# RMSNorm pipeline with a deeper ring of squares and all three group sums issued first, plus buffer placement, a top-k split constant and renames

A Trainium2 kernel in raw Bass, reviewed for correctness before it was run.

## The reference

~~~python
import functools
import jax, jax.numpy as jnp
from jax import lax
import numpy as np
D_MODEL = 1024
BATCH = 1
SEQ = 1024
DEPTH = 2
DEC_BATCH = 8
DEC_SEQ = 16
PAST_LEN = 2048
CHUNK = 64
N_MIXERS = 2
N_HGRN_LAYERS = (DEPTH + 1) // 2
N_DSA_LAYERS = DEPTH // 2
EPS = 1e-6
HG_HEADS = 8
HG_KDIM = 128
HG_VDIM = D_MODEL // HG_HEADS
HG_FDIM = HG_HEADS * HG_KDIM
HG_IN = 2 * HG_FDIM + 2 * D_MODEL
REC_BLOCK = 32
N_HEADS = 16
HEAD_DIM = D_MODEL // N_HEADS
N_KV_HEADS = 4
N_GROUPS = N_HEADS // N_KV_HEADS
IDX_HEADS = 8
IDX_DIM = 64
TOPK_MAX = 256
Q_BLOCK = 64
ROPE_THETA = 500000.0
DSA_IN = N_HEADS * HEAD_DIM + 2 * N_KV_HEADS * HEAD_DIM + IDX_HEADS * IDX_DIM + IDX_DIM + IDX_HEADS
D_FF = 2816
CONV_W = 3
kernel_name = 'hybrid_hgrn2_dsa_stream_step'
F32 = jnp.float32
def rms_norm(x, g):
    xf = x.astype(F32)
    y = xf * lax.rsqrt(jnp.mean(xf * xf, axis=-1, keepdims=True) + EPS)
    return (y * g.astype(F32)).astype(x.dtype)
def layer_norm(x, w, b):
    xf = x.astype(F32)
    mu = jnp.mean(xf, axis=-1, keepdims=True)
    var = jnp.mean(jnp.square(xf - mu), axis=-1, keepdims=True)
    return ((xf - mu) * lax.rsqrt(var + EPS) * w.astype(F32) + b.astype(F32)).astype(x.dtype)
def partial_rope(x, pos):
    rot = x.shape[-1] // 4
    half = rot // 2
    inv_freq = ROPE_THETA ** (-jnp.arange(half, dtype=F32) / half)
    ang = pos.astype(F32)[:, None] * inv_freq[None, :]
    cos = jnp.cos(ang)[:, None, :]
    sin = jnp.sin(ang)[:, None, :]
    xf = x.astype(F32)
    x1, x2, rest = xf[..., :half], xf[..., half:rot], xf[..., rot:]
    out = jnp.concatenate([x1 * cos - x2 * sin, x2 * cos + x1 * sin, rest], axis=-1)
    return out.astype(x.dtype)
def hgrn_recurrence(S0, q, k, v, logf, block):
    B, T, H, K = q.shape
    V = v.shape[-1]
    n = T // block
    def to_blocks(a):
        return a.reshape(B, n, block, H, a.shape[-1]).transpose(1, 0, 3, 2, 4)
    tri = jnp.tril(jnp.ones((block, block), dtype=bool))
    def step(S, xs):
        qb, kb, vb, gb = xs
        G = jnp.cumsum(gb, axis=2)
        diff = G[:, :, :, None, :] - G[:, :, None, :, :]
        decay = jnp.exp(jnp.where(tri[:, :, None], diff, -jnp.inf))
        A = jnp.einsum('bhtk,bhsk,bhtsk->bhts', qb, kb, decay)
        o = jnp.einsum('bhts,bhsv->bhtv', A, vb) + jnp.einsum('bhtk,bhkv->bhtv', qb * jnp.exp(G), S)
        G_last = G[:, :, -1:, :]
        S_new = jnp.exp(G_last[:, :, 0, :])[..., None] * S + jnp.einsum(
            'bhsk,bhsv->bhkv', kb * jnp.exp(G_last - G), vb)
        return S_new, o
    S, o = lax.scan(step, S0, (to_blocks(q), to_blocks(k), to_blocks(v), to_blocks(logf)))
    o = o.transpose(1, 0, 3, 2, 4).reshape(B, T, H, V)
    return o, S
def hgrn_mixer(h, S0, w_in, lb, norm_g, w_out):
    B, T, _ = h.shape
    proj = h @ w_in
    q = proj[..., :HG_FDIM].astype(F32)
    f = proj[..., HG_FDIM:2 * HG_FDIM].astype(F32)
    i = proj[..., 2 * HG_FDIM:2 * HG_FDIM + D_MODEL].astype(F32)
    g = proj[..., 2 * HG_FDIM + D_MODEL:].astype(F32)
    fg = lb + (1.0 - lb) * jax.nn.sigmoid(f)
    q = jax.nn.silu(q).reshape(B, T, HG_HEADS, HG_KDIM)
    k = (1.0 - fg).reshape(B, T, HG_HEADS, HG_KDIM)
    logf = jnp.log(fg).reshape(B, T, HG_HEADS, HG_KDIM)
    v = i.reshape(B, T, HG_HEADS, HG_VDIM)
    block = REC_BLOCK if T % REC_BLOCK == 0 else T
    o, S = hgrn_recurrence(S0.astype(F32), q, k, v, logf, block)
    o = rms_norm(o, norm_g) * jax.nn.silu(g).reshape(B, T, HG_HEADS, HG_VDIM)
    out = o.reshape(B, T, D_MODEL).astype(h.dtype) @ w_out
    return out, S.astype(h.dtype)
def dsa_attention(q, k_all, v_all, qi, ki_all, w_idx, q_pos, n_sel):
    B, T = q.shape[:2]
    L = k_all.shape[1]
    blk = Q_BLOCK if T % Q_BLOCK == 0 else T
    n = T // blk
    key_chunk = jnp.arange(L) // CHUNK
    scale = HEAD_DIM ** -0.5
    def blocks(a):
        return a.reshape((B, n, blk) + a.shape[2:]).swapaxes(0, 1)
    def one_block(xs):
        qb, qib, wb, pb = xs
        admissible = key_chunk[None, :] <= (pb // CHUNK)[:, None]
        dots = jnp.einsum('bthd,bsd->bths', qib, ki_all, preferred_element_type=F32)
        score = jnp.einsum('bth,bths->bts', wb.astype(F32), jax.nn.relu(dots))
        score = jnp.where(admissible[None], score, -jnp.inf)
        sel_val, sel_idx = lax.top_k(score, n_sel)
        valid = sel_val > -jnp.inf
        kg = jax.vmap(lambda kb, ib: kb[ib])(k_all, sel_idx)
        vg = jax.vmap(lambda vb, ib: vb[ib])(v_all, sel_idx)
        qg = qb.reshape(B, blk, N_KV_HEADS, N_GROUPS, HEAD_DIM)
        logits = jnp.einsum('btkgd,btskd->btkgs', qg, kg, preferred_element_type=F32) * scale
        logits = jnp.where(valid[:, :, None, None, :], logits, -jnp.inf)
        p = jax.nn.softmax(logits, axis=-1).astype(vg.dtype)
        o = jnp.einsum('btkgs,btskd->btkgd', p, vg)
        return o.reshape(B, blk, N_HEADS * HEAD_DIM)
    out = lax.map(one_block, (blocks(q), blocks(qi), blocks(w_idx), q_pos.reshape(n, blk)))
    return out.swapaxes(0, 1).reshape(B, T, N_HEADS * HEAD_DIM)
def dsa_mixer(h, k_cache, v_cache, ki_cache, w_in, kln_w, kln_b, w_out):
    B, T, _ = h.shape
    past = k_cache.shape[1]
    pos = past + jnp.arange(T)
    o1 = N_HEADS * HEAD_DIM
    o2 = o1 + N_KV_HEADS * HEAD_DIM
    o3 = o2 + N_KV_HEADS * HEAD_DIM
    o4 = o3 + IDX_HEADS * IDX_DIM
    o5 = o4 + IDX_DIM
    proj = h @ w_in
    q = partial_rope(proj[..., :o1].reshape(B, T, N_HEADS, HEAD_DIM), pos)
    k = partial_rope(proj[..., o1:o2].reshape(B, T, N_KV_HEADS, HEAD_DIM), pos)
    v = proj[..., o2:o3].reshape(B, T, N_KV_HEADS, HEAD_DIM)
    qi = partial_rope(proj[..., o3:o4].reshape(B, T, IDX_HEADS, IDX_DIM), pos)
    ki = layer_norm(proj[..., o4:o5], kln_w, kln_b)
    ki = partial_rope(ki[:, :, None, :], pos)[:, :, 0, :]
    wi = proj[..., o5:] * (IDX_HEADS * IDX_DIM) ** -0.5
    k_all = jnp.concatenate([k_cache.astype(k.dtype), k], axis=1)
    v_all = jnp.concatenate([v_cache.astype(v.dtype), v], axis=1)
    ki_all = jnp.concatenate([ki_cache.astype(ki.dtype), ki], axis=1)
    n_sel = min(TOPK_MAX, (past + T) // 4)
    o = dsa_attention(q, k_all, v_all, qi, ki_all, wi, pos, n_sel)
    return o @ w_out, k, v, ki
def conv_ffn(h, state, w_in, conv_w, conv_b, w_down):
    T = h.shape[1]
    gu = h @ w_in
    a, u = gu[..., :D_FF], gu[..., D_FF:]
    a_ext = jnp.concatenate([state.astype(a.dtype), a], axis=1)
    c = conv_b
    for j in range(CONV_W):
        c = c + a_ext[:, j:j + T] * conv_w[j]
    y = (jax.nn.silu(c) * u) @ w_down
    return y, a_ext[:, -(CONV_W - 1):]
def trunk(x, hg_state, conv_state, k_cache, v_cache, ki_cache,
          norm_mix, norm_ffn, norm_final, hg_w_in, hg_lb, hg_norm, hg_w_out,
          ds_w_in, ds_kln_w, ds_kln_b, ds_w_out, ffn_w_in, ffn_conv_w, ffn_conv_b, ffn_w_down):
    lower_bounds = jnp.cumsum(jax.nn.softmax(hg_lb.astype(F32), axis=0), axis=0)
    new_hg, new_conv, new_k, new_v, new_ki = [], [], [], [], []
    for i in range(DEPTH):
        j = i // N_MIXERS
        h = rms_norm(x, norm_mix[i])
        if i % N_MIXERS == 0:
            out, S = hgrn_mixer(h, hg_state[j], hg_w_in[j], lower_bounds[j], hg_norm[j], hg_w_out[j])
            new_hg.append(S)
        else:
            out, k, v, ki = dsa_mixer(h, k_cache[j], v_cache[j], ki_cache[j],
                                      ds_w_in[j], ds_kln_w[j], ds_kln_b[j], ds_w_out[j])
            new_k.append(k)
            new_v.append(v)
            new_ki.append(ki)
        x = x + out
        h = rms_norm(x, norm_ffn[i])
        out, cs = conv_ffn(h, conv_state[i], ffn_w_in[i], ffn_conv_w[i], ffn_conv_b[i], ffn_w_down[i])
        new_conv.append(cs)
        x = x + out
    y = rms_norm(x, norm_final)
    return (y, jnp.stack(new_hg), jnp.stack(new_conv),
            jnp.stack(new_k), jnp.stack(new_v), jnp.stack(new_ki))
def setup_inputs(seed: int = 0) -> dict:
    key = jax.random.key(seed)
    ks = jax.random.split(key, 22)
    def nrm(k, shape, scale):
        return jax.random.normal(k, shape, F32) * scale
    return {
        'x_prompt': nrm(ks[0], (BATCH, SEQ, D_MODEL), 1.0),
        'x_sample': nrm(ks[1], (DEC_BATCH, DEC_SEQ, D_MODEL), 1.0),
        'cache_k': nrm(ks[2], (N_DSA_LAYERS, DEC_BATCH, PAST_LEN, N_KV_HEADS, HEAD_DIM), 1.0),
        'cache_v': nrm(ks[3], (N_DSA_LAYERS, DEC_BATCH, PAST_LEN, N_KV_HEADS, HEAD_DIM), 1.0),
        'cache_kidx': nrm(ks[4], (N_DSA_LAYERS, DEC_BATCH, PAST_LEN, IDX_DIM), 1.0),
        'state_hgrn': nrm(ks[5], (N_HGRN_LAYERS, DEC_BATCH, HG_HEADS, HG_KDIM, HG_VDIM), 0.5),
        'state_conv': nrm(ks[6], (DEPTH, DEC_BATCH, CONV_W - 1, D_FF), 1.0),
        'norm_mix': 1.0 + nrm(ks[7], (DEPTH, D_MODEL), 0.02),
        'norm_ffn': 1.0 + nrm(ks[8], (DEPTH, D_MODEL), 0.02),
        'norm_final': 1.0 + nrm(ks[9], (D_MODEL,), 0.02),
        'hg_w_in': nrm(ks[10], (N_HGRN_LAYERS, D_MODEL, HG_IN), D_MODEL ** -0.5),
        'hg_lb': nrm(ks[11], (N_HGRN_LAYERS + 1, HG_FDIM), 0.1),
        'hg_norm': 1.0 + nrm(ks[12], (N_HGRN_LAYERS, HG_VDIM), 0.02),
        'hg_w_out': nrm(ks[13], (N_HGRN_LAYERS, D_MODEL, D_MODEL), D_MODEL ** -0.5),
        'ds_w_in': nrm(ks[14], (N_DSA_LAYERS, D_MODEL, DSA_IN), D_MODEL ** -0.5),
        'ds_kln_w': 1.0 + nrm(ks[15], (N_DSA_LAYERS, IDX_DIM), 0.02),
        'ds_kln_b': nrm(ks[16], (N_DSA_LAYERS, IDX_DIM), 0.02),
        'ds_w_out': nrm(ks[17], (N_DSA_LAYERS, N_HEADS * HEAD_DIM, D_MODEL), (N_HEADS * HEAD_DIM) ** -0.5),
        'ffn_w_in': nrm(ks[18], (DEPTH, D_MODEL, 2 * D_FF), D_MODEL ** -0.5),
        'ffn_conv_w': nrm(ks[19], (DEPTH, CONV_W, D_FF), CONV_W ** -0.5),
        'ffn_conv_b': nrm(ks[20], (DEPTH, D_FF), 0.02),
        'ffn_w_down': nrm(ks[21], (DEPTH, D_FF, D_MODEL), D_FF ** -0.5),
    }
def reference(x_prompt, x_sample, cache_k, cache_v, cache_kidx, state_hgrn, state_conv,
              norm_mix, norm_ffn, norm_final, hg_w_in, hg_lb, hg_norm, hg_w_out,
              ds_w_in, ds_kln_w, ds_kln_b, ds_w_out, ffn_w_in, ffn_conv_w, ffn_conv_b, ffn_w_down):
    run = functools.partial(
        trunk, norm_mix=norm_mix, norm_ffn=norm_ffn, norm_final=norm_final,
        hg_w_in=hg_w_in, hg_lb=hg_lb, hg_norm=hg_norm, hg_w_out=hg_w_out,
        ds_w_in=ds_w_in, ds_kln_w=ds_kln_w, ds_kln_b=ds_kln_b, ds_w_out=ds_w_out,
        ffn_w_in=ffn_w_in, ffn_conv_w=ffn_conv_w, ffn_conv_b=ffn_conv_b, ffn_w_down=ffn_w_down)
    b = x_prompt.shape[0]
    dt = x_prompt.dtype
    hg0 = jnp.zeros((N_HGRN_LAYERS, b, HG_HEADS, HG_KDIM, HG_VDIM), dt)
    conv0 = jnp.zeros((DEPTH, b, CONV_W - 1, D_FF), dt)
    k0 = jnp.zeros((N_DSA_LAYERS, b, 0, N_KV_HEADS, HEAD_DIM), dt)
    v0 = jnp.zeros((N_DSA_LAYERS, b, 0, N_KV_HEADS, HEAD_DIM), dt)
    ki0 = jnp.zeros((N_DSA_LAYERS, b, 0, IDX_DIM), dt)
    y_prompt, hg_p, conv_p, k_p, v_p, ki_p = run(x_prompt, hg0, conv0, k0, v0, ki0)
    y_sample, hg_s, conv_s, k_s, v_s, ki_s = run(x_sample, state_hgrn, state_conv, cache_k, cache_v, cache_kidx)
    return (y_prompt, y_sample, k_p, v_p, ki_p, hg_p, conv_p, k_s, v_s, ki_s, hg_s, conv_s)
_drawn_inputs = setup_inputs
def setup_inputs(seed=0):
    import zlib
    import numpy as np
    out = dict(_drawn_inputs(seed))
    spreads = {}
    factors = {'norm_final': 23.023,
     'hg_norm': 10.926,
     'ds_kln_w': 26.891,
     'ffn_conv_b': 3.391,
     'norm_ffn': 2.706,
     'ds_kln_b': 21.051,
     'cache_k': 5.077,
     'cache_v': 3.984,
     'cache_kidx': 4.284,
     'ds_w_out': 3.069}
    for name, (base, spread) in spreads.items():
        noise = np.random.default_rng([zlib.crc32(name.encode()), seed]).standard_normal(out[name].shape)
        drawn = base * np.exp(spread * noise) if base else spread * noise
        out[name] = __import__('jax').numpy.asarray(drawn.astype(out[name].dtype))
    for name, factor in factors.items():
        out[name] = (out[name] * factor).astype(out[name].dtype)
    return out
~~~

## The kernel before

This version passed the check below.

Parts that the change does not touch are left out, as marked.

~~~python
from contextlib import ExitStack
import numpy as np
import concourse.bass as bass
from concourse import mybir
ALU = mybir.AluOpType
ACT = mybir.ActivationFunctionType
AX = mybir.AxisListType
F32 = mybir.dt.float32
F32R = mybir.dt.float32r
BF16 = mybir.dt.bfloat16
P = 128
EPS = 1e-6
D = 1024
KB = D // P
T_PROMPT = 1024
DEC_B = 8
DEC_T = 16
T_SAMPLE = DEC_B * DEC_T
T = T_PROMPT + T_SAMPLE
NT = T // P
PT = NT - 1
G = 3
GT = T // G
SLAB = KB * P
PAST = 2048
HEADS = 8
CH = 64
NC = T_PROMPT // CH
SB = 16
NS = CH // SB
NCH = NC + DEC_B
CLAMP = 1e18
D_FF = 2816
FB = D_FF // P
CONV_W = 3
BANK = 512
NEG = -1e30
# ... lines 38 to 44 left out
class Space:
    def __init__(self, nc, at, end):
        self.nc, self.at, self.end = nc, at, end
    def take(self, name, shape, dtype=F32, at=None):
        size = int(np.prod(shape[1:])) * (2 if dtype == BF16 else 4)
        size = (size + 31) // 32 * 32
        if at is None:
            at = self.at
            self.at += size
            assert self.at <= self.end, (name, self.at - self.end)
        t = self.nc.alloc_sbuf_tensor_at(name, list(shape), dtype, offset=at)
        t_at[name] = at
        return t
t_at = {}
class Norm:
    R = 3
    def __init__(self, env, x, gain, ones, h_hi, h_lo, sq, std, t, banks, x_in=None):
        self.x, self.gain, self.ones, self.h_hi, self.h_lo = x, gain, ones, h_hi, h_lo
        self.x_in = x_in
        self.sq, self.std, self.t, self.banks = sq, std, t, banks
        self.squared, self.summed, self.rooted, self.scaled, self.hi_done, self.lo_done = env["norm_sems"]
        self.blocks, self.groups = env["norms"] * G * KB, env["norms"] * G
        env["norms"] += 1
    def square(self, act, g, kb):
        u = g * KB + kb
        if self.x_in and kb == 0:
            act.wait_ge(self.x_in[g], 16)
        if u >= self.R:
            act.wait_ge(self.summed, self.blocks + u - self.R + 1)
        act.activation(self.sq[:, u % self.R], self.x[:, kb, g * GT:(g + 1) * GT], ACT.Square).then_inc(self.squared, 1)
    def root(self, act, g):
        act.wait_ge(self.summed, self.blocks + (g + 1) * KB)
        act.activation(self.std[:, g], self.banks[g][:, 0:GT], ACT.Sqrt, bias=EPS).then_inc(self.rooted, 1)
    def high(self, act, g, kb):
        u = g * KB + kb
        act.wait_ge(self.scaled, self.blocks + u + 1)
        act.activation(self.h_hi[:, kb, g * GT:(g + 1) * GT], self.t[:, u % self.R], ACT.Copy).then_inc(self.hi_done, 1)
    def wait_group(self, eng, g):
        eng.wait_ge(self.lo_done, self.blocks + (g + 1) * KB)
    def on_scalar(self, act, between):
        for kb in range(KB):
            self.square(act, 0, kb)
        for g in range(G):
            self.root(act, g)
            for kb in range(KB):
                self.high(act, g, kb)
                if g + 1 < G:
                    self.square(act, g + 1, kb)
            if g == 0:
                between()
    def on_tensor(self, pe, g):
        for kb in range(KB):
            u = g * KB + kb
            pe.wait_ge(self.squared, self.blocks + u + 1)
            pe.matmul(self.banks[g][:, 0:GT], self.ones[:, :], self.sq[:, u % self.R], start=kb == 0,
                      stop=kb == KB - 1).then_inc(self.summed, 1)
    def on_vector(self, dve, between):
        for g in range(G):
            dve.wait_ge(self.rooted, self.groups + g + 1)
            dve.reciprocal(self.std[:, g], self.std[:, g])
            dve.drain()
            for kb in range(KB):
                u = g * KB + kb
                if u >= self.R:
                    dve.wait_ge(self.lo_done, self.blocks + u - self.R + 1)
                dve.scalar_tensor_tensor(self.t[:, u % self.R], self.x[:, kb, g * GT:(g + 1) * GT], self.gain[:, kb:kb + 1],
                                         self.std[:, g], ALU.mult, ALU.mult).then_inc(self.scaled, 1)
            if g == 0:
                between()
    def on_pool(self, pool):
        for u in range(G * KB):
            g, kb = divmod(u, KB)
            pool.wait_ge(self.hi_done, self.blocks + u + 1)
            pool.tensor_tensor(self.h_lo[:, kb, g * GT:(g + 1) * GT], self.t[:, u % self.R],
                               self.h_hi[:, kb, g * GT:(g + 1) * GT].bitcast(F32), ALU.subtract).then_inc(self.lo_done, 1)
class Slabs:
    def __init__(self, nc, sem, tag, weights, first, n, ring, raw, hi, lo, tick):
        self.weights, self.first, self.n, self.ring = weights, first, n, ring
        self.raw, self.hi, self.lo, self.tick = raw, hi, lo, tick
        self.loaded = [sem(f"{tag}_loaded{k}") for k in range(2)]
# ... lines 125 to 127 left out
    def load_all(self, sp):
        for s in range(2):
            sp.dma_start(self.raw[:, s], self.weights[self.first + s]).then_inc(self.loaded[s], 16)
        with sp.Fori(1, self.n // 2) as m:
            for par in range(2):
                hold(sp, self.lo_done, m * 2 + par - 1, self.tick["sp"])
                sp.dma_start(self.raw[:, par], self.weights[m * 2 + (self.first + par)]).then_inc(self.loaded[par], 16)
        if self.n % 2:
            s = self.n - 1
            sp.wait_ge(self.lo_done, s - 1)
            sp.dma_start(self.raw[:, 0], self.weights[self.first + s]).then_inc(self.loaded[0], 16)
    def split_hi(self, act, s, half, slot, par, used):
        hold(act, self.loaded[par], (half + 1) * 16, self.tick["act"])
# ... lines 141 to 160 left out
def hgrn_phase(nc, env, x):
# ... lines 162 to 171 left out
    k_end = take("hg_k_end", [P, T])
    k_endT = take("hg_k_endT", [P, NT, P])
    turn_rows = k_endT[:, :, :].rearrange("p t c -> p (t c)")
    vals = take("hg_v", [P, NT, P])
# ... lines 176 to 178 left out
    k_mid = take("hg_k_mid", [P, NC * SB * NS * (NS + 1) // 2])
    states = take("hg_states", [P, NC, P], at=t_at["hg_k_mid"])
    k_mids = take("hg_k_mids", [P, T_SAMPLE])
    v_own = take("hg_v_own", [P, DEC_B, P])
    s_new = take("hg_s_new", [P, DEC_B, P], at=t_at["hg_v_own"])
    s_old = take("hg_s_old", [P, DEC_B, P])
    o_hi, o_lo = take("hg_o_hi", [P, T], F32R), take("hg_o_lo", [P, T], F32R)
    o_work = take("hg_o_work", [P, T], at=t_at["hg_o_lo"])[:, :]
    keep = take("hg_keep", [P, T], BF16)
    e_end = take("hg_e_end", [P, NCH])
    tri, own = take("hg_tri", [P, CH]), take("hg_own", [P, P])
    own_b = take("hg_own_b", [P, DEC_B])
    lbs = take("hg_lbs", [P, 2, HEADS, 1])
    small = take("hg_small", [P, KB + 1])
    lb_t = take("hg_lb_t", [P, 2, HEADS, 1])
    sq = take("hg_sq", [P, Norm.R, GT], at=t_at["hg_k_endT"])
    std = take("hg_std", [P, G, GT], at=t_at["hg_o_hi"])
    nt = take("hg_nt", [P, Norm.R, GT], at=t_at["hg_o_lo"])
    with ExitStack() as ctx:
        lin = [ctx.enter_context(nc.psum_tensor(f"hg_lin{g}", [P, BANK], F32)) for g in range(G)]
        rb = [ctx.enter_context(nc.psum_tensor(f"hg_rec{g}", [P, BANK], F32)) for g in range(5)]
        W = Slabs(nc, sem, "hg", io["weights"], 0, 40, 2, raw, w_hi, w_lo, tick)
        N = Norm(env, x, small, const["ones"], h_hi, h_lo, sq, std, nt, lin, env["x_in"])
        consts_in = sem("hg_consts_in")
        lb_ready = sem("hg_lb_ready")
# ... lines 204 to 214 left out
        gated = sem("hg_gated")
        block = ctx.enter_context(nc.Block())
        def k_at(i):
            return NC * SB * i * (i + 1) // 2
# ... lines 219 to 497 left out
                body(h, par0)
            over_bodies(dve, body_)
            dve.drain()
        @block.tensor
        def _(pe):
            tk = tick["pe"]
            ident = const["ident"]
            N.on_tensor(pe, 0)
            N.on_tensor(pe, 1)
            def body(h, par0):
                r = h - 1
                has_out = body_slabs(h)
                first = units_before(h)
                if has(h, 1, 9):
                    hold(pe, f_dve, r * 4 + 4, tk)
                    hold(pe, q_dve, r * 2 + 2, tk)
                    if has(h, 2, 9):
                        hold(pe, n_dve, r * 2 - 1, tk)
                    for t in range(NT):
                        i = pe.transpose(rb[t // 4][:, t % 4 * P:(t % 4 + 1) * P], k_end[:, t * P:(t + 1) * P], ident[:, :])
                    i.then_inc(turned, 1)
                    for c in range(NC):
                        rows, col = c % 2 * CH, c // 2 * CH
                        for i_ in range(NS):
                            n = SB * (i_ + 1)
                            at = k_at(i_) + c * n
                            pe.matmul(rb[3][rows:rows + n, col + i_ * SB:col + (i_ + 1) * SB], k_mid[:, at:at + n],
                                      q_mid[:, c * CH + i_ * SB:c * CH + (i_ + 1) * SB], start=True, stop=True)
                    pe.matmul(rb[4][:, 0:P], k_mids[:, :], q_mid[:, T_PROMPT:T], start=True, stop=True).then_inc(att_done, 1)
# ... lines 527 to 549 left out
                if has(h, 0, 8):
                    hold(pe, W.lo_done, slab_no(h, 0) + 1, tk)
                    for g in range(G):
                        if isinstance(h, int) and h == 0:
                            N.wait_group(pe, g)
                        elif isinstance(h, int) and h == 1:
                            pe.wait_ge(act_evac, 12 - 2 + g)
                        else:
                            hold(pe, dve_evac, (h - 1) * 24 - 2 + g, tk)
                        W.block(pe, lin[g][:, 0:GT], pars(par0, h, 0), h_hi, h_lo, g).then_inc(W.units, 1)
                        if isinstance(h, int) and h == 0 and g == 0:
                            N.on_tensor(pe, 2)
                if has(h, 1, 9):
                    hold(pe, chained, r * 2 + 1, tk)
                    pe.matmul(rb[0][:, :], k_endT[:, NT - 1, :], v_own[:, 4:8, :].rearrange("p b v -> p (b v)"),
                              start=True, stop=True).then_inc(ds_done, 1)
                    for c in range(NC):
                        rows = slice(c % 2 * CH, (c % 2 + 1) * CH)
                        out = rb[1 + c % 2][:, c // 2 * CH:(c // 2 + 1) * CH]
                        pe.matmul(out, vals[rows, c // 2, :], attT[rows, c // 2 * CH:(c // 2 + 1) * CH], start=True, stop=c == 0)
                        if c:
                            pe.matmul(out, states[:, c - 1, :], q_dec[:, c * CH:(c + 1) * CH], start=False, stop=True)
                    pe.matmul(rb[3][:, 0:P], vals[:, NT - 1, :], attTs[:, :], start=True, stop=False)
                    hold(pe, s_in, (r + 1) * 16, tk)
                    for b in range(DEC_B):
                        i = pe.matmul(rb[3][:, b * DEC_T:(b + 1) * DEC_T], s_old[:, b, :],
                                      q_dec[:, T_PROMPT + b * DEC_T:T_PROMPT + (b + 1) * DEC_T], start=False, stop=b == DEC_B - 1)
                    i.then_inc(o_done, 1)
                if has(h, 0, 8):
# ... lines 579 to 606 left out
def ffn_phase(nc, env, x, layer):
    io, const, sem, tick = env["io"], env["const"], env["sem"], env["tick"]
    tag = f"ff{layer}"
    sp_ = Space(nc, env["free"], env["end"])
    def take(name, shape, dtype=F32, at=None):
        return sp_.take(tag + name, shape, dtype, None if at is None else t_at[tag + at])
    RING = 3
    h_hi, h_lo = take("h_hi", [P, KB, T], F32R), take("h_lo", [P, KB, T], F32R)
    raw = take("raw", [P, 2, SLAB])
    w_hi, w_lo = take("w_hi", [P, RING, SLAB], F32R), take("w_lo", [P, RING, SLAB], F32R)
    W_EXT = CONV_W - 1
    SEQ_EXT = DEC_T + W_EXT
    ext_cols = W_EXT + T_PROMPT + DEC_B * SEQ_EXT
    a_ext = take("a_ext", [P, 2, ext_cols])
    conv = take("conv", [P, 2, T])
    y = take("y", [P, T])
    y_hi, y_lo = take("y_hi", [P, 4, T], F32R), take("y_lo", [P, 4, T], F32R)
    state = take("state", [P, FB, DEC_B, W_EXT])
    ends = take("ends", [P, FB, (1 + DEC_B) * W_EXT])
    conv_p = take("conv_p", [P, FB, CONV_W + 1])
    gain = take("gain", [P, KB])
    sq = take("sq", [P, Norm.R, GT], at="a_ext")
    std = take("std", [P, G, GT], at="conv")
    nt = take("nt", [P, Norm.R, GT], at="y")
    CHUNKS = FB // 2
    SLABS = 2 * FB + FB
    with ExitStack() as ctx:
        lin = [ctx.enter_context(nc.psum_tensor(f"{tag}lin{g}", [P, BANK], F32)) for g in range(2 * G)]
        W = Slabs(nc, sem, tag, io["weights"], env["ffn_first"][layer], SLABS, RING, raw, w_hi, w_lo, tick)
        N = Norm(env, x, gain, const["ones"], h_hi, h_lo, sq, std, nt, lin)
        consts_in = sem(tag + "_consts_in")
        a_out = sem(tag + "_a_out")
# ... lines 639 to 646 left out
        out_done = sem(tag + "_out_done")
        block = ctx.enter_context(nc.Block())
        def units_before(c):
            return 0 if isinstance(c, int) and c == 0 else c * 36 - 24
# ... lines 651 to 682 left out
        def _(pool):
            tk = tick["pool"]
            N.on_pool(pool)
            pool.wait_ge(consts_in, 48)
            pool.wait_ge(N.squared, N.blocks + G * KB)
            pool.wait_ge(N.summed, N.blocks + G * KB)
            for i in range(2):
                pool.memset(a_ext[:, i, 0:W_EXT], 0.0)
# ... lines 691 to 710 left out
        def _(act):
# ... lines 712 to 729 left out
            def silu(c, j):
                hold(act, conv_done, c * 2 + j + 1, tk)
                act.activation(conv[:, j], conv[:, j], ACT.Silu).then_inc(silu_done, 1)
            def y_high(c, par, j):
                hold(act, u_out, (c * 2 + j) * 3 + 3, tk)
# ... lines 735 to 754 left out
        def _(dve):
# ... lines 756 to 790 left out
            def y_low(c, par, j):
                hold(dve, y_split, c * 2 + j + 1, tk)
                dve.tensor_tensor(y_lo[:, 2 * par + j], y[:, :], y_hi[:, 2 * par + j].bitcast(F32), ALU.subtract).then_inc(y_done, 1)
            def body(c, par):
                end = isinstance(c, int) and c == CHUNKS
# ... lines 796 to 809 left out
                if not (isinstance(c, int) and c == 0):
                    first = units_before(c) + (0 if end else 12)
                    dve.drain()
                    for n in range(KB * G):
                        nb, g = divmod(n, G)
                        hold(dve, W.units, first + n + 1, tk)
                        xs = x[:, nb, g * GT:(g + 1) * GT]
                        dve.tensor_tensor(xs, xs, lin[n % 6][:, 0:GT], ALU.add).then_inc(down_out, 1)
            over_chunks(dve, body)
            dve.drain()
        @block.tensor
        def _(pe):
            tk = tick["pe"]
            N.on_tensor(pe, 0)
            N.on_tensor(pe, 1)
            def body(c, par):
                start, end = (isinstance(c, int) and c == v for v in (0, CHUNKS))
                if not end:
                    for k in range(4):
                        j, up = divmod(k, 2)
                        hold(pe, W.lo_done, slab_base(c) + k + 1, tk)
                        for g in range(G):
                            if k == 0 and start:
                                N.wait_group(pe, g)
                            elif k >= 2 or (isinstance(c, int) and c == 1):
                                hold(pe, u_out if up else a_out, (c * 2 + j - 1) * 3 + g + 1, tk)
                            elif not start:
                                hold(pe, down_out, (c - 2) * 24 + 19 + 3 * up + g, tk)
                            W.block(pe, lin[3 * up + g][:, 0:GT], slot(c, k), h_hi, h_lo, g).then_inc(W.units, 1)
                            if k == 0 and start and g == 0:
                                N.on_tensor(pe, 2)
                if not start:
                    k0 = 0 if end else 4
                    hold(pe, W.lo_done, slab_base(c) + k0 + 2, tk)
                    hold(pe, y_done, c * 2, tk)
                    for n in range(KB * G):
                        nb, g = divmod(n, G)
                        if n < 6 and not end:
                            hold(pe, u_out if n >= 3 else a_out, c * 6 + 3 + n % 3 + 1, tk)
                        else:
                            hold(pe, down_out, (c - 1) * 24 + n - 5, tk)
                        for j in range(2):
                            src = 2 * (1 - par) + j
                            i = W.product(pe, lin[n % 6][:, 0:GT], slot(c, k0 + j), nb * P, y_hi[:, src, g * GT:(g + 1) * GT],
                                          y_lo[:, src, g * GT:(g + 1) * GT], j == 0, j == 1)
                        i.then_inc(W.units, 1)
            over_chunks(pe, body)
HEAD_D = 64
N_HEADS = 16
N_KV = 4
GROUP = N_HEADS // N_KV
QB = N_HEADS // 2
IDX_H = 8
IDX_B = IDX_H // 2
ROT = HEAD_D // 4
TOPK = 256
CHUNK = 64
THETA = 500000.0
S_KEYS = PAST + DEC_T
A_KEYS = PAST + T_SAMPLE
TAKEN = -3e38
BARRED = -1e38
DSA_PROJ = IDX_B + 1 + 1 + 2 + 2 + QB
KI_SLAB, WI_SLAB, K_SLAB, V_SLAB, Q_SLAB = IDX_B, IDX_B + 1, IDX_B + 2, IDX_B + 4, IDX_B + 6
# ... lines 874 to 893 left out
def dsa_constants():
    pos = np.concatenate([np.arange(T_PROMPT), np.tile(PAST + np.arange(DEC_T), DEC_B)]).astype(np.float32)
# ... lines 896 to 910 left out
def dsa_space(nc, env):
    sp_ = Space(nc, env["free"], env["end"])
    env["k"] = sp_.take("at_k", [P, 2, T])
    env["v"] = sp_.take("at_v", [P, NT, N_KV * HEAD_D])
    env["ki"] = sp_.take("at_ki", [P, T])
    env["wi"] = sp_.take("at_wi", [P, NT, IDX_H])
    env["at_free"] = sp_.at
def project_phase(nc, env, x):
    dsa_space(nc, env)
    io, const, sem, tick = env["io"], env["const"], env["sem"], env["tick"]
    k_sb, v_sb, ki, wi = env["k"], env["v"], env["ki"], env["wi"]
    take = Space(nc, env["at_free"], env["end"]).take
    h_hi, h_lo = take("pj_h_hi", [P, KB, T], F32R), take("pj_h_lo", [P, KB, T], F32R)
    raw = take("pj_raw", [P, 2, SLAB])
    w_hi, w_lo = take("pj_w_hi", [P, 2, SLAB], F32R), take("pj_w_lo", [P, 2, SLAB], F32R)
    rows = take("pj_rows", [P, 2, T])
    swapped = take("pj_swapped", [P, T])
    roped = take("pj_roped", [P, 2, T])
    cos, sin = take("pj_cos", [P, T]), take("pj_sin", [P, T])
    ln = take("pj_ln", [P, 2])
    gain = take("pj_gain", [P, KB])
    sq = take("pj_sq", [P, Norm.R, GT], at=t_at["pj_roped"])
    std = take("pj_std", [P, G, GT], at=t_at["pj_swapped"])
    nt = take("pj_nt", [P, Norm.R, GT], at=t_at["pj_roped"] + 4 * T)
    WI_SCALE = float(np.float32((IDX_H * HEAD_D) ** -0.5))
    SWAP = list(range(ROT // 2, ROT)) + list(range(ROT // 2)) + list(range(ROT, 32))
    with ExitStack() as ctx:
        lin = [ctx.enter_context(nc.psum_tensor(f"pj_lin{g}", [P, BANK], F32)) for g in range(G)]
        lnb = [ctx.enter_context(nc.psum_tensor(f"pj_ln{g}", [P, BANK], F32)) for g in range(G)]
        W = Slabs(nc, sem, "pj", io["weights"], HG_SLABS + FFN_SLABS, DSA_PROJ, 2, raw, w_hi, w_lo, tick)
        N = Norm(env, x, gain, const["ones"], h_hi, h_lo, sq, std, nt, lin)
# ... lines 942 to 947 left out
        tok_set, tok_turned = sem("pj_tok_set"), sem("pj_tok_turned")
        block = ctx.enter_context(nc.Block())
        FIRST_Q = IDX_B + 3
        @block.sync
# ... lines 952 to 976 left out
        def _(act):
# ... lines 978 to 991 left out
            for s in range(Q_SLAB):
# ... lines 993 to 995 left out
                elif s == WI_SLAB:
# ... lines 997 to 1001 left out
                    act.wait_ge(ln_dve, 1)
                    act.activation(swapped[:, :], rows[:, 0, :], ACT.Square).then_inc(ln_act, 1)
                    act.wait_ge(ln_pe, 2)
                    for g in range(G):
# ... lines 1006 to 1070 left out
            lo(last + 1, 1)
            for par in range(2):
                rope_rows(last + par, 0, 1 - par, roped[:, par, :], par, 16 * (IDX_B + QB - 2) // 2)
            dve.drain()
        @block.tensor
        def _(pe):
            tk = tick["pe"]
            N.on_tensor(pe, 0)
            N.on_tensor(pe, 1)
            def project(s, par):
                hold(pe, W.lo_done, s + 1, tk)
                for g in range(G):
                    if isinstance(s, int) and s == 0:
                        N.wait_group(pe, g)
                    hold(pe, evac, (s - 1) * 3 + g + 1, tk)
                    W.block(pe, lin[g][:, 0:GT], par, h_hi, h_lo, g).then_inc(W.units, 1)
                    if isinstance(s, int) and s == 0 and g == 0:
                        N.on_tensor(pe, 2)
            def turn(n, buf):
                for g in range(G):
                    pe.wait_ge(tok_set, 3 * n + g + 1)
                    for tile in range(3 * g, 3 * g + 3):
                        i = pe.transpose(lin[g][:, (tile - 3 * g) * P:(tile - 3 * g + 1) * P], rows[:, buf, tile * P:(tile + 1) * P],
                                         const["ident"][:, :])
                    i.then_inc(tok_turned, 1)
            def ln_mean(src):
                for g in range(G):
# ... lines 1098 to 1112 left out
            with pe.Fori(0, QB // 2) as m:
                for par in range(2):
                    project(m * 2 + (Q_SLAB + par), par)
def mask_at(tile):
    return P * tile * (tile + 1) // 2
FIRST_TOP = TOPK // P
EARLY_TOP = range(FIRST_TOP, FIRST_TOP + 2)
LATE_TOP = range(FIRST_TOP + 2, PT)
STEPS = 2 * TOPK // 8
LATE_STEPS_EARLY = 16
def score_at(tile):
    return mask_at(tile) - mask_at(FIRST_TOP)
def top_step(dve, top, scores, taking):
    for n, score in enumerate(scores):
        if taking:
            dve.match_replace(score, top[:, n, :], score, TAKEN)
        else:
            dve.max(top[:, n, :], score)
    dve.drain()
def mask_from(dve, mask, score):
    return dve.tensor_scalar(mask, score, TAKEN * 0.7, NEG, ALU.is_gt, ALU.mult)
def select_phase(nc, env, x):
    io, sem, tick = env["io"], env["sem"], env["tick"]
    ki, wi = env["ki"], env["wi"]
    sp_ = Space(nc, env["at_free"], env["end"])
    take = sp_.take
    mask_p, mask_s = take("mask_p", [P, mask_at(PT)], BF16), take("mask_s", [P, A_KEYS], BF16)
    env["mask_p"], env["mask_s"] = mask_p, mask_s
    env["o_t"] = take("o_t", [P, QB, T])
    env["o_end"] = sp_.at
    score_p, score_s = take("score_p", [P, score_at(PT)]), take("score_s", [P, S_KEYS])
    top, tail, other = take("se_top", [P, 2, 8]), take("se_tail", [P, DEC_T]), take("se_other", [P, DEC_B])
    env["score_p"], env["score_s"], env["top"], env["tail"], env["other"] = score_p, score_s, top, tail, other
    env["scores_end"] = sp_.at
    qi = take("se_qi", [P, IDX_B, T])
    qi_b = take("se_qi_b", [P, DEC_B, IDX_B, DEC_T])
# ... lines 1149 to 1162 left out
    NCHK = len(chunks)
    units = [(b, c) for b in range(DEC_B) for c in range(NCHK)]
    with ExitStack() as ctx:
        bank = [ctx.enter_context(nc.psum_tensor(f"se_bank{n}", [P, BANK], F32)) for n in range(8)]
# ... lines 1167 to 1190 left out
        def _(pe):
# ... lines 1192 to 1213 left out
            def head_sum(u):
# ... lines 1215 to 1217 left out
                pe.matmul(acc[c][:, 0:n], w_sel[:, b, :], relu_s[:, u % 3, 0:n], start=b == 0, stop=b == DEC_B - 1)\
                    .then_inc(summed, 1)
            for u, (b, c) in enumerate(units):
                a, e = chunks[c]
# ... lines 1222 to 1235 left out
        def _(act):
# ... lines 1237 to 1250 left out
            for u, (b, c) in enumerate(units):
                n = chunks[c][1] - chunks[c][0]
                act.wait_ge(dots_done, u + 1)
                if u >= 3:
                    act.wait_ge(summed, u - 2)
                act.activation(relu_s[:, u % 3, 0:n], dots[u % 3][:, 0:n], ACT.Relu).then_inc(relu_done, 1)
            act.wait_ge(summed, len(units))
            for c, (a, e) in enumerate(chunks):
                i = act.activation(score_s[:, a:e], acc[c][:, 0:e - a], ACT.Copy)
# ... lines 1260 to 1314 left out
def attend_prompt_phase(nc, env, x):
# ... lines 1316 to 1339 left out
    with ExitStack() as ctx:
        bank = [ctx.enter_context(nc.psum_tensor(f"ap_bank{n}", [P, BANK], F32)) for n in range(8)]
# ... lines 1342 to 1363 left out
        def _(pe):
            def scores(n, half):
                t, j = blocks[n]
                rows = slice(half * HEAD_D, (half + 1) * HEAD_D)
# ... lines 1368 to 1377 left out
            def turn(n, half):
# ... lines 1379 to 1384 left out
                i.then_inc(turned, 1)
            def values(n, half):
                t, j = blocks[n]
                pe.wait_ge(turned_out, 2 * n + half + 1)
# ... lines 1389 to 1452 left out
        def _(dve):
            def take_top(first, end):
                for r in range(first, end):
                    ts = tops[row_of[r]]
# ... lines 1457 to 1500 left out
def attend_sample_phase(nc, env, x):
# ... lines 1502 to 1510 left out
    NCHK = len(chunks)
# ... lines 1512 to 1515 left out
    UNITS = 2 * DEC_B
    with ExitStack() as ctx:
        bank = [ctx.enter_context(nc.psum_tensor(f"as_bank{n}", [P, BANK], F32)) for n in range(8)]
# ... lines 1519 to 1527 left out
        def _(sp):
# ... lines 1529 to 1531 left out
            def load(b, par):
# ... lines 1533 to 1538 left out
                if not (isinstance(b, int) and b < 2):
                    hold(sp, pv_done, b * 2 - 2, tk)
                sp.dma_start(vals[:, par], io["cache_v"][b]).then_inc(vals_in[par], 16)
            load(0, 0)
            load(1, 1)
# ... lines 1544 to 1552 left out
                    pool.tensor_copy(q_u[:, p], q[:, GROUP * p:GROUP * (p + 1), :].rearrange("p g (b t) -> p g b t", t=DEC_T)[:, :, b, :])\
                        .then_inc(q_set, 1)
            put_q(0)
            with pool.Fori(1, DEC_B) as b:
                put_q(b)
        @block.tensor
        def _(pe):
            tk = tick["pe"]
            pe.wait_ge(consts_in, 32)
            def scores(u, b, p, half_b, c):
                a, e = chunks[c]
                if c == 0:
                    hold(pe, q_set, u + 1, tk)
                    hold(pe, keys_in[p], (b + 1) * 16, tk)
                hold(pe, read, (u - 1) * NCHK + c + 1, tk)
                out = qk[c]
                pe.matmul(out[:, 0:e - a], rows_of[:, b, :], mask_s[:, a:e], start=True, stop=False)
                for half in range(2):
                    rows = slice(half * HEAD_D, (half + 1) * HEAD_D)
                    rhs = keys[rows, p, a:e] if c < NCHK - 1 else k_sb[rows, p, T_PROMPT:T]
                    i = pe.matmul(out[rows, 0:e - a], q_u[rows, p].rearrange("p g t -> p (g t)"), rhs, start=False, stop=True)
                i.then_inc(qk_done, 1)
            def turn(u, p, c):
                if c == 0:
                    hold(pe, exped, u + 1, tk)
                hold(pe, turned_out, u * NCHK + c - 1, tk)
                lo, hi = tiles[c]
                for n in range(lo, hi):
                    i = pe.transpose(tr[(c + p * NCHK) % 2][:, (n - lo) * P:(n - lo + 1) * P], probs[:, p, n * P:(n + 1) * P], const["ident"][:, :])
                i.then_inc(turned, 1)
            def values(u, b, p, par, half_b):
                hold(pe, turned_out, (u + 1) * NCHK, tk)
                if p == 0:
                    hold(pe, vals_in[par], (half_b + 1) * 16, tk)
                hold(pe, o_copied, u, tk)
                n = PAST // P
                for c in range(n + 1):
                    rhs = vals[:, par, c, p * P:(p + 1) * P] if c < n else v_sb[:, NT - 1, p * P:(p + 1) * P]
                    i = pe.matmul(ob[:, 0:P], probs_t[:, c * P:(c + 1) * P], rhs, start=c == 0, stop=c == n)
                i.then_inc(pv_done, 1)
            def turn_o(u):
                hold(pe, o_out, u + 1, tk)
                pe.transpose(ob[:, P:2 * P], o[:, :], const["ident"][:, :]).then_inc(o_turned, 1)
            def body(b, par, half_b, first=False):
                for p in range(2):
                    u = b * 2 + p
                    for c in range(NCHK):
                        scores(u, b, p, half_b, c)
                        if not (first and p == 0):
                            turn(u - 1, 1 - p, c)
                    if not (first and p == 0):
                        if p == 0:
                            values(u - 1, b - 1, 1, 1 - par, None)
                        else:
                            values(u - 1, b, 0, par, half_b)
                        turn_o(u - 1)
            body(0, 0, 0, True)
            body(1, 1, 0)
            with pe.Fori(1, DEC_B // 2) as m:
                body(m * 2, 0, m)
                body(m * 2 + 1, 1, m)
            for c in range(NCHK):
                turn(UNITS - 1, 1, c)
            values(UNITS - 1, DEC_B - 1, 1, 1, None)
            turn_o(UNITS - 1)
        @block.scalar
        def _(act):
# ... lines 1620 to 1623 left out
            def copy(u, p, c):
# ... lines 1625 to 1628 left out
                act.activation(probs_t[:, a:e], tr[(c + p * NCHK) % 2][:, 0:e - a], ACT.Copy).then_inc(turned_out, 1)
            def body(b, first=False):
                for p in range(2):
                    u = b * 2 + p
# ... lines 1633 to 1642 left out
        def _(dve):
# ... lines 1644 to 1655 left out
            def outputs(u, b, p):
# ... lines 1657 to 1668 left out
                i.then_inc(o_copied, 1)
            def body(b, first=False):
                for p in range(2):
                    maxima(b * 2 + p, p)
# ... lines 1673 to 1679 left out
def attend_out_phase(nc, env, x):
# ... lines 1681 to 1687 left out
    with ExitStack() as ctx:
        lin = [ctx.enter_context(nc.psum_tensor(f"ao_lin{g}", [P, BANK], F32)) for g in range(G)]
        W = Slabs(nc, sem, "ao", io["weights"], HG_SLABS + FFN_SLABS + DSA_PROJ, KB, 2, raw, w_hi, w_lo, tick)
# ... lines 1691 to 1730 left out
def final_phase(nc, env, x):
# ... lines 1732 to 1737 left out
    with ExitStack() as ctx:
        bank = [ctx.enter_context(nc.psum_tensor(f"fn_bank{g}", [P, BANK], F32)) for g in range(G)]
# ... lines 1740 to 1751 left out
        def _(act):
            for g in range(G):
                for kb in range(KB):
                    if g:
                        act.wait_ge(summed, (g - 1) * KB + kb + 1)
                    act.activation(sq[:, kb], x[:, kb, g * GT:(g + 1) * GT], ACT.Square).then_inc(squared, 1)
                act.wait_ge(summed, (g + 1) * KB)
                act.activation(std[:, g], bank[g][:, 0:GT], ACT.Sqrt, bias=EPS).then_inc(rooted, 1)
        @block.tensor
        def _(pe):
            for u in range(G * KB):
                pe.wait_ge(squared, u + 1)
                pe.matmul(bank[u // KB][:, 0:GT], const["ones"][:, :], sq[:, u % KB], start=u % KB == 0,
                          stop=u % KB == KB - 1).then_inc(summed, 1)
        @block.vector
        def _(dve):
# ... lines 1768 to 1778 left out
FFN_SLABS = 3 * FB
HG_SLABS = 5 * HEADS
# ... lines 1781 to 1829 left out
OUTS = {
# ... lines 1831 to 1840 left out
    sp.dma_start(x[:, :, cols], io["x"][:, :, cols]).then_inc(x_in[g], 16)
def program(nc, io, phases=None):
    io["q_t"] = nc.dram_tensor("q_t", (QB, P, T), F32, kind="Internal").ap()
    io["qi_t"] = nc.dram_tensor("qi_t", (IDX_B, P, T), F32, kind="Internal").ap()
    with ExitStack() as ctx:
        sem = lambda name: ctx.enter_context(nc.semaphore(name))
        tick = dict.fromkeys(("pe", "act", "dve", "pool", "sp"), sem("tick"))
        end = nc.sbuf_usable_end // 32 * 32
        free = (nc.sbuf_base + 31) // 32 * 32
        arena = ctx.enter_context(nc.sbuf_tensor("arena", [P, (end - free) // 4 - 16], F32))
        sp_ = Space(nc, free, end)
        x = sp_.take("x", [P, KB, T])
        const = {n: sp_.take("c_" + n, [P, P]) for n in ("ident", "ones", "ones_v")}
        env = {"io": io, "const": const, "sem": sem, "tick": tick, "free": sp_.at, "end": end,
               "x_in": [sem(f"x_in{g}") for g in range(G)], "ffn_first": FFN_FIRST, "ffn_gain": (1, 3),
               "norms": 0, "norm_sems": [sem("norm_" + n) for n in ("squared", "summed", "rooted", "scaled", "hi_done", "lo_done")]}
        consts_in = sem("consts_in")
        with nc.Block() as block:
            @block.sync
# ... lines 1860 to 1867 left out
PHASES = [("hgrn", hgrn_phase), ("ffn0", lambda nc, env, x: ffn_phase(nc, env, x, 0)), ("proj", project_phase),
          ("select", select_phase), ("attp", attend_prompt_phase), ("atts", attend_sample_phase), ("ato", attend_out_phase),
          ("ffn1", lambda nc, env, x: ffn_phase(nc, env, x, 1)), ("final", final_phase)]
FFN_FIRST = (HG_SLABS, HG_SLABS + FFN_SLABS + DSA_PROJ + KB)
def kernel(**inputs):
    import concourse.bacc as bacc
    from concourse.bass_utils import run_bass_kernel_spmd
    nc = bacc.Bacc("TRN2", target_bir_lowering=False, num_devices=1)
    arrays = layout({name: np.asarray(a) for name, a in inputs.items()})
    io = {name: nc.dram_tensor("in_" + name, a.shape, mybir.dt.from_np(a.dtype), kind="ExternalInput").ap()
          for name, a in arrays.items()}
    for name, shape in OUTS.items():
        io[name] = nc.dram_tensor("out_" + name, shape, F32, kind="ExternalOutput").ap()
# ... lines 1881 to 1893 left out
~~~

## The change

The norm's square buffer grows from three slots to eight. ScalarE can then square two whole token groups before the first root, and TensorE sums all three groups before it starts the projections. Buffers that alias the larger ring are moved: the FFN puts `std` on `y_lo`, and the DSA projection gives `sq` its own space. Eight rather than sixteen selection steps of the late tiles run in the select phase, and a parameter and an unused variable are tidied.

~~~diff
--- before.py
+++ after.py
@@ -57,8 +57,9 @@
         return t
 t_at = {}
 class Norm:
     R = 3
+    SQ = KB
     def __init__(self, env, x, gain, ones, h_hi, h_lo, sq, std, t, banks, x_in=None):
         self.x, self.gain, self.ones, self.h_hi, self.h_lo = x, gain, ones, h_hi, h_lo
         self.x_in = x_in
         self.sq, self.std, self.t, self.banks = sq, std, t, banks
@@ -68,11 +69,11 @@
     def square(self, act, g, kb):
         u = g * KB + kb
         if self.x_in and kb == 0:
             act.wait_ge(self.x_in[g], 16)
-        if u >= self.R:
-            act.wait_ge(self.summed, self.blocks + u - self.R + 1)
-        act.activation(self.sq[:, u % self.R], self.x[:, kb, g * GT:(g + 1) * GT], ACT.Square).then_inc(self.squared, 1)
+        if u >= self.SQ:
+            act.wait_ge(self.summed, self.blocks + u - self.SQ + 1)
+        act.activation(self.sq[:, u % self.SQ], self.x[:, kb, g * GT:(g + 1) * GT], ACT.Square).then_inc(self.squared, 1)
     def root(self, act, g):
         act.wait_ge(self.summed, self.blocks + (g + 1) * KB)
         act.activation(self.std[:, g], self.banks[g][:, 0:GT], ACT.Sqrt, bias=EPS).then_inc(self.rooted, 1)
     def high(self, act, g, kb):
@@ -81,23 +82,24 @@
         act.activation(self.h_hi[:, kb, g * GT:(g + 1) * GT], self.t[:, u % self.R], ACT.Copy).then_inc(self.hi_done, 1)
     def wait_group(self, eng, g):
         eng.wait_ge(self.lo_done, self.blocks + (g + 1) * KB)
     def on_scalar(self, act, between):
-        for kb in range(KB):
-            self.square(act, 0, kb)
+        for g in range(2):
+            for kb in range(KB):
+                self.square(act, g, kb)
         for g in range(G):
             self.root(act, g)
             for kb in range(KB):
                 self.high(act, g, kb)
-                if g + 1 < G:
-                    self.square(act, g + 1, kb)
+                if g == 0:
+                    self.square(act, 2, kb)
             if g == 0:
                 between()
     def on_tensor(self, pe, g):
         for kb in range(KB):
             u = g * KB + kb
             pe.wait_ge(self.squared, self.blocks + u + 1)
-            pe.matmul(self.banks[g][:, 0:GT], self.ones[:, :], self.sq[:, u % self.R], start=kb == 0,
+            pe.matmul(self.banks[g][:, 0:GT], self.ones[:, :], self.sq[:, u % self.SQ], start=kb == 0,
                       stop=kb == KB - 1).then_inc(self.summed, 1)
     def on_vector(self, dve, between):
         for g in range(G):
             dve.wait_ge(self.rooted, self.groups + g + 1)
@@ -190,9 +192,9 @@
     own_b = take("hg_own_b", [P, DEC_B])
     lbs = take("hg_lbs", [P, 2, HEADS, 1])
     small = take("hg_small", [P, KB + 1])
     lb_t = take("hg_lb_t", [P, 2, HEADS, 1])
-    sq = take("hg_sq", [P, Norm.R, GT], at=t_at["hg_k_endT"])
+    sq = take("hg_sq", [P, Norm.SQ, GT], at=t_at["hg_k_endT"])
     std = take("hg_std", [P, G, GT], at=t_at["hg_o_hi"])
     nt = take("hg_nt", [P, Norm.R, GT], at=t_at["hg_o_lo"])
     with ExitStack() as ctx:
         lin = [ctx.enter_context(nc.psum_tensor(f"hg_lin{g}", [P, BANK], F32)) for g in range(G)]
@@ -503,8 +505,9 @@
             tk = tick["pe"]
             ident = const["ident"]
             N.on_tensor(pe, 0)
             N.on_tensor(pe, 1)
+            N.on_tensor(pe, 2)
             def body(h, par0):
                 r = h - 1
                 has_out = body_slabs(h)
                 first = units_before(h)
@@ -556,10 +559,8 @@
                             pe.wait_ge(act_evac, 12 - 2 + g)
                         else:
                             hold(pe, dve_evac, (h - 1) * 24 - 2 + g, tk)
                         W.block(pe, lin[g][:, 0:GT], pars(par0, h, 0), h_hi, h_lo, g).then_inc(W.units, 1)
-                        if isinstance(h, int) and h == 0 and g == 0:
-                            N.on_tensor(pe, 2)
                 if has(h, 1, 9):
                     hold(pe, chained, r * 2 + 1, tk)
                     pe.matmul(rb[0][:, :], k_endT[:, NT - 1, :], v_own[:, 4:8, :].rearrange("p b v -> p (b v)"),
                               start=True, stop=True).then_inc(ds_done, 1)
@@ -624,10 +625,10 @@
     state = take("state", [P, FB, DEC_B, W_EXT])
     ends = take("ends", [P, FB, (1 + DEC_B) * W_EXT])
     conv_p = take("conv_p", [P, FB, CONV_W + 1])
     gain = take("gain", [P, KB])
-    sq = take("sq", [P, Norm.R, GT], at="a_ext")
-    std = take("std", [P, G, GT], at="conv")
+    sq = take("sq", [P, Norm.SQ, GT], at="a_ext")
+    std = take("std", [P, G, GT], at="y_lo")
     nt = take("nt", [P, Norm.R, GT], at="y")
     CHUNKS = FB // 2
     SLABS = 2 * FB + FB
     with ExitStack() as ctx:
@@ -821,8 +822,9 @@
         def _(pe):
             tk = tick["pe"]
             N.on_tensor(pe, 0)
             N.on_tensor(pe, 1)
+            N.on_tensor(pe, 2)
             def body(c, par):
                 start, end = (isinstance(c, int) and c == v for v in (0, CHUNKS))
                 if not end:
                     for k in range(4):
@@ -835,10 +837,8 @@
                                 hold(pe, u_out if up else a_out, (c * 2 + j - 1) * 3 + g + 1, tk)
                             elif not start:
                                 hold(pe, down_out, (c - 2) * 24 + 19 + 3 * up + g, tk)
                             W.block(pe, lin[3 * up + g][:, 0:GT], slot(c, k), h_hi, h_lo, g).then_inc(W.units, 1)
-                            if k == 0 and start and g == 0:
-                                N.on_tensor(pe, 2)
                 if not start:
                     k0 = 0 if end else 4
                     hold(pe, W.lo_done, slab_base(c) + k0 + 2, tk)
                     hold(pe, y_done, c * 2, tk)
@@ -928,9 +928,9 @@
     roped = take("pj_roped", [P, 2, T])
     cos, sin = take("pj_cos", [P, T]), take("pj_sin", [P, T])
     ln = take("pj_ln", [P, 2])
     gain = take("pj_gain", [P, KB])
-    sq = take("pj_sq", [P, Norm.R, GT], at=t_at["pj_roped"])
+    sq = take("pj_sq", [P, Norm.SQ, GT])
     std = take("pj_std", [P, G, GT], at=t_at["pj_swapped"])
     nt = take("pj_nt", [P, Norm.R, GT], at=t_at["pj_roped"] + 4 * T)
     WI_SCALE = float(np.float32((IDX_H * HEAD_D) ** -0.5))
     SWAP = list(range(ROT // 2, ROT)) + list(range(ROT // 2)) + list(range(ROT, 32))
@@ -1076,17 +1076,16 @@
         def _(pe):
             tk = tick["pe"]
             N.on_tensor(pe, 0)
             N.on_tensor(pe, 1)
+            N.on_tensor(pe, 2)
             def project(s, par):
                 hold(pe, W.lo_done, s + 1, tk)
                 for g in range(G):
                     if isinstance(s, int) and s == 0:
                         N.wait_group(pe, g)
                     hold(pe, evac, (s - 1) * 3 + g + 1, tk)
                     W.block(pe, lin[g][:, 0:GT], par, h_hi, h_lo, g).then_inc(W.units, 1)
-                    if isinstance(s, int) and s == 0 and g == 0:
-                        N.on_tensor(pe, 2)
             def turn(n, buf):
                 for g in range(G):
                     pe.wait_ge(tok_set, 3 * n + g + 1)
                     for tile in range(3 * g, 3 * g + 3):
@@ -1118,9 +1117,9 @@
 FIRST_TOP = TOPK // P
 EARLY_TOP = range(FIRST_TOP, FIRST_TOP + 2)
 LATE_TOP = range(FIRST_TOP + 2, PT)
 STEPS = 2 * TOPK // 8
-LATE_STEPS_EARLY = 16
+LATE_STEPS_EARLY = 8
 def score_at(tile):
     return mask_at(tile) - mask_at(FIRST_TOP)
 def top_step(dve, top, scores, taking):
     for n, score in enumerate(scores):
@@ -1558,9 +1557,9 @@
         @block.tensor
         def _(pe):
             tk = tick["pe"]
             pe.wait_ge(consts_in, 32)
-            def scores(u, b, p, half_b, c):
+            def scores(u, b, p, vals_no, c):
                 a, e = chunks[c]
                 if c == 0:
                     hold(pe, q_set, u + 1, tk)
                     hold(pe, keys_in[p], (b + 1) * 16, tk)
@@ -1579,12 +1578,12 @@
                 lo, hi = tiles[c]
                 for n in range(lo, hi):
                     i = pe.transpose(tr[(c + p * NCHK) % 2][:, (n - lo) * P:(n - lo + 1) * P], probs[:, p, n * P:(n + 1) * P], const["ident"][:, :])
                 i.then_inc(turned, 1)
-            def values(u, b, p, par, half_b):
+            def values(u, b, p, par, vals_no):
                 hold(pe, turned_out, (u + 1) * NCHK, tk)
                 if p == 0:
-                    hold(pe, vals_in[par], (half_b + 1) * 16, tk)
+                    hold(pe, vals_in[par], (vals_no + 1) * 16, tk)
                 hold(pe, o_copied, u, tk)
                 n = PAST // P
                 for c in range(n + 1):
                     rhs = vals[:, par, c, p * P:(p + 1) * P] if c < n else v_sb[:, NT - 1, p * P:(p + 1) * P]
@@ -1592,20 +1591,20 @@
                 i.then_inc(pv_done, 1)
             def turn_o(u):
                 hold(pe, o_out, u + 1, tk)
                 pe.transpose(ob[:, P:2 * P], o[:, :], const["ident"][:, :]).then_inc(o_turned, 1)
-            def body(b, par, half_b, first=False):
+            def body(b, par, vals_no, first=False):
                 for p in range(2):
                     u = b * 2 + p
                     for c in range(NCHK):
-                        scores(u, b, p, half_b, c)
+                        scores(u, b, p, vals_no, c)
                         if not (first and p == 0):
                             turn(u - 1, 1 - p, c)
                     if not (first and p == 0):
                         if p == 0:
                             values(u - 1, b - 1, 1, 1 - par, None)
                         else:
-                            values(u - 1, b, 0, par, half_b)
+                            values(u - 1, b, 0, par, vals_no)
                         turn_o(u - 1)
             body(0, 0, 0, True)
             body(1, 1, 0)
             with pe.Fori(1, DEC_B // 2) as m:
@@ -1846,9 +1845,9 @@
         sem = lambda name: ctx.enter_context(nc.semaphore(name))
         tick = dict.fromkeys(("pe", "act", "dve", "pool", "sp"), sem("tick"))
         end = nc.sbuf_usable_end // 32 * 32
         free = (nc.sbuf_base + 31) // 32 * 32
-        arena = ctx.enter_context(nc.sbuf_tensor("arena", [P, (end - free) // 4 - 16], F32))
+        ctx.enter_context(nc.sbuf_tensor("arena", [P, (end - free) // 4 - 16], F32))
         sp_ = Space(nc, free, end)
         x = sp_.take("x", [P, KB, T])
         const = {n: sp_.take("c_" + n, [P, P]) for n in ("ident", "ones", "ones_v")}
         env = {"io": io, "const": const, "sem": sem, "tick": tick, "free": sp_.at, "end": end,
~~~

## The check

The check is the build for the chip, then a run in the instruction-level simulator with its race detector on. The run must end, and the outputs must be finite and agree with the reference within bounds. The ways it can end:

A. it passes
B. a data race: two accesses to the same memory (SBUF, PSUM or DRAM) that nothing orders, a PSUM bank conflict among them
C. a semaphore race: a wait that different increments can meet, or an increment or clear that is not ordered with a wait and can change what the wait sees
D. deadlock or hang: instructions wait on each other for ever, whether the build finds the cycle, the simulator stops, or the run times out
E. NaN or inf turns up in an output or on the way
F. wrong values: finite, but they differ from the reference by more than the check allows
G. a read of memory that was never written or still holds another tile's data, or an access out of bounds
H. the build refuses the kernel: no space, an operand or instruction that the hardware rules do not allow, or a check of the builder such as low-precision accumulation
I. the chip stops the program with an error

## The review, before the run

**Ring order.** ACT writes slot `u % 8` and PE reads it after `pe.wait_ge(self.squared, self.blocks + u + 1)`. Reuse waits for `self.blocks + u - self.SQ + 1` sums, so u = 8 needs one sum and u = 16 needs nine. That is exactly the matmul that read the slot. Both sides index with `self.SQ`. `t` still uses `R` everywhere: in `high`, `on_vector` and `on_pool`.

**Deadlock.** ACT squares groups 0 and 1, and group 1 needs only the sums of group 0. In the g = 0 loop, `square(act, 2, kb)` needs 9 + kb sums. Those are group 1 sums, whose squares are already issued.

PE now blocks in `on_tensor(pe, 2)` before any `W.block`. It needs the group 2 squares, which sit behind `root(0)` and `high(0, kb)`. These depend on DVE `scaled` and Pool `lo_done`, and neither depends on a projection. `between()` runs after the last square on ACT. `root(2)` needs 24 sums, which PE delivers without waiting for weights. There is no cycle.

**Counts.** Each norm still makes 24 increments of `squared` and `summed`, so `blocks` and any wait on the totals keep their meaning.

**PSUM.** Group g sums into `banks[g]`. The first `W.block` into `lin[g]` follows `N.wait_group(pe, g)`, which implies that root g has read the bank.

**FFN aliases.** `sq` is 8·384·4 = 12288 bytes. `a_ext` is 9376 bytes after padding, so `sq` runs 2912 bytes into `conv`, the next allocation. `std` used to lie there and is now on `y_lo`.
- Pool's memset of `a_ext` waits for all 24 squares and sums.
- Evacuations into `a_ext`, and the convolution after them, depend on `W.units`. PE now increments that only after all three sums, which is stronger than before.
- `std` is 4608 bytes, the first row of `y_lo`. Its first later writer is DVE in `y_low`, behind `y_split`, long after DVE's last read of `std`.
- The DMA-loaded `state`, `conv_p` and `gain` lie beyond `y_lo`.

**Projection space.** At `pj_roped` the ring would have run into `cos` and `sin`, so it gets its own allocation. The phase takes 142912 bytes, plus 23328 for the DSA tensors and 38400 for `x` and the constants: 204640. The FFN phase already needs 208352 in the same arena, so it fits.

**HGRN aliases, the least certain place.** `sq` starts at `hg_k_endT` (4608 bytes), covers `hg_v` (4608), and takes 3072 bytes of whatever the three unshown lines allocate, probably attention buffers. It cannot pass `k_mid`, which is 10240 bytes, so `s_old`, `keep`, `small`, `std` and `nt` are clear.

Anything written there from projection results follows `W.units` and is safe. An initial memset of one of those tensors, issued before the norm is done, would race with ACT's squares into slots 6 and 7. `attT` is a candidate: the sub-block matmuls fill only `rows:rows + n`, so some zeros must come from somewhere, either in SBUF or in the bank. No shown line closes this. The care taken with `conv`, `cos` and `sin` suggests that the layout was checked.

**Top-k split.** `LATE_STEPS_EARLY = 8` is a multiple of four, so the alternation of `max` and `match_replace` stays aligned. The remaining steps go from 48 to 56 of 64. The schedule in `attend_prompt_phase` is not shown. A hard-coded count there would leave the selection short or a mask late, but a named constant suggests that both sides derive from it.

**Renames.** `half_b` becomes `vals_no` in every definition and use of the tensor block. `scores` never reads it. The arena's context stays open in `ctx` without the name.

**Numerics.** The arithmetic and the order of accumulation within each group are unchanged.

Chances: A 0.79, B 0.10, C 0.01, D 0.03, E 0.01, F 0.03, G 0.01, H 0.02, I 0.00.

Forecast: A

## The result

The version passed the check.

## Which parts matter

Each of these was run through the same check:

- the change without its part at lines 91 to 507 (from `if g + 1 < G:`) of the kernel before: was refused by the build ("IndexError: index 3 for dimension 1 is out of range [0, 3) for [128, 3, 384]. Note bass does not support negative indexing. /   line 297, in hgrn_phase: @block.scalar /   line 299, in _: N.on_scalar(act, lambda: W.split_hi(act, 0, 0, 0, 0, 0))")
- the change without its part at lines 560 to 825 (from `if isinstance(h, int) and h == 0 and g == 0:`) of the kernel before: was refused by the build ("IndexError: index 3 for dimension 1 is out of range [0, 3) for [128, 3, 384]. Note bass does not support negative indexing. /   line 713, in ffn_phase: @block.scalar /   line 716, in _: N.on_scalar(act, lambda: W.split_hi(act, 0, 0, 0, 0, 0))")

## Why

The version holds because the longer ring is addressed the same way on both sides, and, where the code is shown, each aliased buffer's next use is ordered after the norm's. The pass, with the race detector on, covers all places below as one run. The variants named as slips were not run unless stated.

**Ring.** ACT writes `self.sq[:, u % self.SQ]` and PE reads the same slot after `pe.wait_ge(self.squared, self.blocks + u + 1)`. Reuse waits for `self.blocks + u - self.SQ + 1` sums. For u = 8 that is one sum, and for u = 23 sixteen, so the matmul that read the slot has finished. A PE index left at `u % self.R` would read slot 0 for u = 3, while ACT had put that square in slot 3.

**Allocation against index.** The two partial variants decide this point. With three slots left in `hg_sq` or in the FFN's `sq`, the build stopped with "index 3 for dimension 1 is out of range [0, 3) for [128, 3, 384]", once in `hgrn_phase` and once in `ffn_phase`. Both stopped while ACT's code was being traced, so neither says anything about order or deadlock.

**Progress.** ACT issues sixteen squares, of which u = 8 to 15 need one to eight sums. Then `root(0)` needs eight sums. `square(act, 2, kb)` needs 9 + kb, which are group 1 sums whose squares come earlier in ACT's order. PE stands in `N.on_tensor(pe, 2)` before any `W.block`. The squares it waits for sit behind `high(0, kb)`, which needs DVE's `scaled`; DVE in turn needs `lo_done` from Pool. None of these needs a projection, so there is no cycle.

**One call, moved and not copied.** The nested `N.on_tensor(pe, 2)` is removed in all three phases where the early call is added. Had both stayed, the second call's waits would already be met. It would add eight extra counts to `summed`, and the next norm's waits, based on `self.blocks`, would pass eight sums early.

**FFN aliases.** Eight slots take 12288 bytes and `a_ext` takes 9376, so slots 6 and 7 reach 2912 bytes into `conv`. With `std` still at `conv`, `std[:, 0]` would cover `conv` bytes 0 to 1535. `root(0)` waits only for eight sums, yet the group 1 squares u = 14 and 15 may still lie unread in slots 6 and 7. The root would overwrite them. Now `std` takes the first row of `y_lo`, which DVE next writes in `y_low`, behind `y_split` and after its own reads of `std`.

**Early projection results.** PE's first `W.units` increment now follows all 24 sums. Anything written into an aliased buffer on the strength of that count comes after PE's last read of the ring. This also protects `hg_v`, which the ring now covers in HGRN, if its writers wait on that count; those lines are not shown.

**Projection space.** At `pj_roped` eight slots would run over `nt`, which lies 4608 bytes on, and past the 9216 bytes of `roped` into `cos`. The separate buffer brings the phase to 204640 bytes, below the FFN's 208352, and the build accepted it.

**Top-k split.** The passing check shows that eight early steps keep the outputs within bounds. No run isolates this constant. The lines shown do not settle by which waits the HGRN tail past `hg_v` is ordered.

## On a chip

The page "PSUM — Partial Sum Buffer" of the Trainium skill says that two engines on one bank and quadrant at once raise an error on the chip. By the code, each group sums in its own bank and ACT's root waits for `summed`, which is attached to the matmuls. Whether the deeper ring saves any time on a chip rests on nothing shown.

## The review in hindsight

The forecast was right. The deciding steps were the ring count ("u = 8 needs one sum and u = 16 needs nine"), the placement of ACT's group 2 squares against PE's early third call, and the byte arithmetic for `a_ext`, `conv` and `pj_roped`. Each of these rests on quoted code. One detail was off: from `pj_roped` the ring would end 3072 bytes into the 4608 of `cos`, short of `sin`, and it would cover `nt`, which the review did not name.

Two closings rested on something weaker than code. "The care taken with `conv`, `cos` and `sin` suggests that the layout was checked" and "a named constant suggests that both sides derive from it" argue from appearance. The pass is consistent with both, but neither sentence was evidence.

The review noted that `std` "used to lie there and is now on `y_lo`" without showing the collision. Counting `std[:, 0]` against slots 6 and 7, with `root(0)` waiting for only eight sums, would have shown that the move was necessary. It also did not say what a leftover nested `on_tensor(pe, 2)` would do to `summed`.

## What to carry to other kernels

When a ring grows, match the slot count at every allocation with the modulus at every index; here two partial variants with three slots left in place were refused by the build. Then measure in bytes what the longer buffer now covers, and find for each covered tensor the waits that order its other reads and writes against the ring's. When work on one engine is moved earlier, list the waits in code order on all the engines involved to look for a cycle, and check that the per-phase totals of increments are unchanged.
